# A change to a kernel

A Trainium2 kernel in raw Bass. Each change is traced through the code before it is run; then its result is given, and at the end why.

## The inputs

From the reference program:

~~~python
D_MODEL = 1024
BATCH = 1
SEQ = 256
DEPTH = 2
HEAD_DIM = 64
MLA_HEADS = 6
MLA_NOPE = 64
MLA_ROPE = 32
MLA_V = 64
MLA_QK = MLA_NOPE + MLA_ROPE
Q_LORA = 256
KV_LORA = 128
SWA_HEADS = 6
SWA_KV_HEADS = 2
SWA_GROUP = SWA_HEADS // SWA_KV_HEADS
WINDOW = 128
SB_HEADS = 4
BLOCK = 128
NUM_BUCKETS = 32
MAX_DISTANCE = 128
D_FF = 2816
ROPE_THETA = 10000.0
EPS = 1e-6
MLA_WIDTH = MLA_HEADS * MLA_V
SWA_WIDTH = SWA_HEADS * HEAD_DIM
SB_WIDTH = SB_HEADS * HEAD_DIM
D_MIX = MLA_WIDTH + SWA_WIDTH + SB_WIDTH
IN_SIZES = (Q_LORA, KV_LORA, MLA_ROPE,
            SWA_HEADS * HEAD_DIM, SWA_KV_HEADS * HEAD_DIM, SWA_KV_HEADS * HEAD_DIM,
            3 * SB_HEADS * HEAD_DIM)
D_IN = Q_LORA + KV_LORA + MLA_ROPE + (SWA_HEADS + 2 * SWA_KV_HEADS) * HEAD_DIM + 3 * SB_HEADS * HEAD_DIM
RET_HEADS = D_MODEL // 128
RET_QK_DIM = 64
RET_V_DIM = 128
RET_QK = RET_HEADS * RET_QK_DIM
RET_V = RET_HEADS * RET_V_DIM
CHUNK = 128
ROPE_BASE = 10000.0
POOL_WINDOWS = (2, 4, 8, 16)
def setup_inputs(seed=0):
    out = dict(first_inputs(seed))
    for name, value in second_inputs(seed + 1).items():
        if name != "x":
            out[name + "_2"] = value
    return out
def setup_inputs(seed=0):
    import zlib
    import numpy as np
    out = dict(_drawn_inputs(seed))
    spreads = {}
    factors = {'q_a_norm': 4.73,
     'mla_q_norm': 5.117,
     'mla_k_norm': 5.285,
     'swa_q_norm': 4.613,
     'swa_k_norm': 5.065,
     'sinks': 8.0,
     'b_ada_2': 4.198,
     'norm1_2': 8.0,
     'pool_scale_2': 3.045,
     'norm2_2': 7.736,
     'final_norm_2': 2.843}
    for name, (base, spread) in spreads.items():
        noise = np.random.default_rng([zlib.crc32(name.encode()), seed]).standard_normal(out[name].shape)
        drawn = base * np.exp(spread * noise) if base else spread * noise
        out[name] = __import__('jax').numpy.asarray(drawn.astype(out[name].dtype))
    for name, factor in factors.items():
        out[name] = (out[name] * factor).astype(out[name].dtype)
    return out
~~~

## The kernel

This version passes the check below. Parts that the changes do not touch are left out, as marked.

~~~python
from contextlib import ExitStack
import math
import numpy as np
import concourse.bass as bass
from concourse import mybir
F32 = mybir.dt.float32
F32R = mybir.dt.float32r
I32 = mybir.dt.int32
BF16 = mybir.dt.bfloat16
ALU = mybir.AluOpType
ACT = mybir.ActivationFunctionType
AX = mybir.AxisListType.X
P = 128
SEQ = 256
NT = SEQ // P
D = 1024
KD = D // P
DFF = 2816
DEPTH = 2
# ... lines 20 to 40 left out
SLOT = 1024
RING = 6
PARTS = 7
STRIPS = DFF // 256
# ... lines 45 to 48 left out
FIRST_RING = 4
MOD_FIRST = [0, 9, 18, 24]
N_MOD = 30
N_GATES = 10
MOD_CHUNKS = [(2, 8), (8, 13), (13, 18), (18, 23), (23, 28), (29, 30)]
RAW_CHUNK = 28
RAW_STRIP = 4
MOD_FIRST_UNITS = 8 * MOD_CHUNKS[0][0]
# ... lines 57 to 59 left out
HALF_STEPS = {"cross": (5, (1, 4)), "silu": (5, (2, 5)), "hi": (5, (3,)), "sum": (4, (1, 3)), "made": (4, (2, 4))}
def made_by_rows(f):
    return sum(1 if g in TURNED else STRIPS for g in range(f))
# ... lines 63 to 71 left out
    return sum(not on_pe(i) and not in_raw(i) for i in range(m))
# ... lines 73 to 83 left out
C_ID, C_EYE, C_MASKW = 0, 128, 160
B_THR, B_FREQ, B_END = 334, 335, 351
C_FIRST = C_MASKW + 384
# ... lines 87 to 91 left out
C_END = C_ROPE2 + 4 * 32
C2_DECAY, C2_POOL = 0, RH * 256
C2_END = C2_POOL + 4 * 384
A_T = 0
A_S = 3072
A_X = 4608
# ... lines 98 to 118 left out
def constants():
# ... lines 120 to 135 left out
    c[:, C_EYE:C_EYE + 32] = row % 32 == np.arange(32)[None, :]
# ... lines 137 to 147 left out
    for n, w in enumerate(POOLW):
        t = np.arange(SEQ)
        m = ((t[:, None] <= t[None, :]) & (t[None, :] - t[:, None] < w)) / np.minimum(t + 1.0, w)[None, :] - np.eye(SEQ)
        c2[:, C2_POOL + 384 * n:C2_POOL + 384 * n + 256] = m[0:P, :]
        c2[:, C2_POOL + 384 * n + 256:C2_POOL + 384 * (n + 1)] = m[P:, P:]
    return c, c2
V_C1, V_C2 = 240, 248
# ... lines 155 to 163 stand in the diff
X_GROUPS = 8
# ... lines 165 to 171 stand in the diff
S_EPS = 84
WARM = (4, 1)
TRB_MERGED = (4, 6, 5, 7)
QK_BANKS = (4, 5, 2, 3, 4, 5)
STICK_BANKS = (0, 1)
# ... lines 177 to 185 left out
PREFETCH = 4
def need(eng, sem, value):
    if not isinstance(value, int) or value > 0:
        eng.wait_ge(sem, value)
def build(nc, A, out):
    with ExitStack() as ctx:
# ... lines 192 to 194 left out
        def S(name):
            if name not in sems:
                sems[name] = ctx.enter_context(nc.semaphore(name))
            return sems[name]
        raw = sb("weights_raw", [P, RING, SLOT])
# ... lines 200 to 206 left out
        con = sb("con", [P, C_END])
# ... lines 208 to 210 left out
        modc = sb("mod_cols", [P, 8 * N_MOD])
        vec = sb("vectors", [P, 3 * P])
# ... lines 213 to 218 left out
        sclA = sb("scale_cols", [P, 8])
# ... lines 220 to 229 left out
        modr = sb("mod_reduced", [P, 8])
        arena = sb("arena", [P, A_END])
        two_banks = [ctx.enter_context(nc.psum_tensor(f"banks{2 * i}", [P, 2, 512], F32)) for i in range(4)]
        bank = [two_banks[i // 2][:, i % 2, :] for i in range(8)]
# ... lines 234 to 237 left out
        ident = con[:, C_ID:C_ID + P]
# ... lines 239 to 243 left out
        hf = ar(A_T, 1024).rearrange("p (r n) -> p r n", r=4)
# ... lines 245 to 249 left out
        def made_half(f, b, j, step):
            per, first = HALF_STEPS[step]
# ... lines 252 to 254 left out
        modm = ar(A_T + 2048, 256).rearrange("p (k j) -> p k j", k=8)
# ... lines 256 to 258 left out
        xn = ar(A_X, 2048).rearrange("p (t n) -> p t n", t=NT)
# ... lines 260 to 299 left out
        phases = []
        for blk in range(2):
            for l in range(DEPTH):
                m0 = MOD_FIRST[2 * blk + l]
                if blk == 0:
# ... lines 305 to 308 left out
                    phases.append(("ffn", n, dict(f=2 * l + 1, gu=A["w_ffn2_gu"][l], down=A["w_ffn2_down"][l], g=V_NORMG + 24 * l + 16, mod=m0 + 6, half=0.5)))
                    n += UNITS_FFN
                else:
                    phases.append(("mid2", n, dict(l=l, g=V_N1 + 8 * l, mod=m0, at=mid2_units(n, l))))
                    n += UNITS_MID2 + (8 if l == 1 else 0)
                    phases.append(("ffn", n, dict(f=4 + l, gu=A["w_ffn_in_2"][l], down=A["w_ffn_out_2"][l], g=V_N2 + 8 * l, mod=m0 + 3, half=1.0)))
# ... lines 315 to 323 left out
            c, b = OUT_GROUPS[g][0][i], bank[OUT_GROUPS[g][1]]
            return c, b[:, 256 * i:256 * (i + 1)]
        total_units = n
        def sum_bank(chunk):
# ... lines 328 to 334 stand in the diff
                eng.wait_ge(S("mod_used"), taken(8 * chunk + 8))
        def mod_rows(m):
            name, layer, col = mod_source(m // 8)
            k = m % 8
            if m < MOD_FIRST_UNITS:
                return A["w_mod_first"][k * P:(k + 1) * P, col:col + D]
            return A[name][layer][col + k * P:col + (k + 1) * P, :]
# ... lines 342 to 359 stand in the diff
            return tiles[c // 2][:, c % 2:c % 2 + w, :].rearrange("p k n -> p (k n)")
        def hT_tiles(tile, dst0):
            return [tile[:, dst0 + c:dst0 + c + 2, :] for c in range(0, KD - dst0, 2)]
        def latent(c):
            src = bank[c // 2][:, 256 * (c % 2):256 * (c % 2 + 1)]
            return (src, ahi[:, 0, c, :], alo[:, 0, c, :]) if c < 2 else (src, kvhi[:, 0, :], kvlo[:, 0, :])
        raw_at = phases[-2][2]["at"]
# ... lines 367 to 371 left out
        def mod_load(eng, m):
            was = max(i for i in range(-MOD_RING, m) if (m - i) % MOD_RING == 0 and not in_raw(i))
            if m < MOD_FIRST_UNITS:
                same = [i for i in range(m) if first_home(i) == first_home(m)]
                if same:
                    eng.wait_ge(S("mod_read"), same[-1] - same[-1] // 8 + 1)
            elif on_pe(was):
                eng.wait_ge(S("mod_summed"), was // 8 + 1)
            else:
                need(eng, S("mod_used"), taken(was + 1))
            eng.dma_start(mod_tile(m), mod_rows(m)).then_inc(S(mod_sem(m)), 16)
        def first_home(m):
            return m if m < FIRST_RING + RING else (m - RING) % FIRST_RING if m < 2 * FIRST_RING + RING else m - RING
        def mod_tile(m):
            if m >= MOD_FIRST_UNITS:
                return modw[m % MOD_RING]
# ... lines 388 to 393 stand in the diff
        block = ctx.enter_context(nc.Block())
        @block.sync
        def _(sp):
            sp.dma_start(vec[:, :], A["vectors"]).then_inc(S("vec_loaded"), 16)
            sp.dma_start(ar(A_BIAS, B_END), A["pairs"]).then_inc(S("pos_loaded"), 16)
            def gu_strip(n0, w, b, pairs=(0, 1)):
                for h in pairs:
                    n = n0 + 2 * h
# ... lines 402 to 408 stand in the diff
                for u in range(2):
                    src = w[k0 + u * P:k0 + (u + 1) * P, :]
                    sp.dma_start(raw[:, slot + u, :], src).then_inc(S(f"w_loaded{slot // 2}"), 16)
            def strip_pairs(n0, w, width):
                for u in range(KD // 2):
                    nn = n0 + u
                    if u % 2 == 0:
                        sp.wait_ge(S("lo_done"), nn - RING + 2)
                    sp.dma_start(raw[:, nn % RING, 0:2 * width], w[u, :, 0:2 * width]).then_inc(S(f"w_loaded{nn % RING // 2}"), 16)
            for m in range(MOD_FIRST_UNITS):
                mod_load(sp, m)
            sp.wait_ge(S("mod_read"), 6)
            gu_strip(RING, phases[0][2]["gu"], 0, (0,))
            sp.wait_ge(S("mod_summed"), 1)
            gu_strip(RING, phases[0][2]["gu"], 0, (1,))
            for kind, n0, a in phases:
# ... lines 425 to 431 stand in the diff
                    else:
                        gu_strip(n0, a["gu"], 0)
                    for b in range(1, STRIPS):
                        c = n0 + 4 + 6 * (b - 1)
                        gu_strip(c, a["gu"], b)
                        rows_pair(c + 4, a["down"], 256 * (b - 1))
                        if b == 2 and n0 + UNITS_FFN == total_units:
                            sp.dma_start(fin, A["final_norm_2"].partition_broadcast(P)).then_inc(S("final_gain"), 16)
                    rows_pair(n0 + UNITS_FFN - 2, a["down"], 256 * (STRIPS - 1))
                elif kind == "mid1":
                    l = a["l"]
                    strip_pairs(n0, A["w_in"][l, 0], 512)
                    if l > 0:
                        sp.wait_ge(S("win_normed"), l)
                        sp.wait_ge(S("rope_gained"), l)
                        sp.wait_ge(S("sink_exp"), l)
                        for dst, src in ((gq96[:, 0, :], "mla_q_norm"), (gq96[:, 1, :], "mla_k_norm"),
                                         (gw64[:, 0, :], "swa_q_norm"), (gw64[:, 1, :], "swa_k_norm"), (sink[:, :], "sinks")):
                            sp.dma_start(dst, A[src][l].partition_broadcast(P)).then_inc(S("gains_loaded"), 16)
                    strip_pairs(n0 + 4, A["w_in"][l, 1], 512)
                    nn = n0 + 8
                    sp.wait_ge(S("lo_done"), nn - RING + 2)
                    wv = A["w_uq"][l].rearrange("(k p) n -> p k n", p=P)
                    for u in range(2):
                        dst = raw[:, (nn + u) % RING, 0:576].rearrange("p (k n) -> p k n", k=2)
                        sp.dma_start(dst, wv[:, :, 288 * u:288 * (u + 1)]).then_inc(S(f"w_loaded{nn % RING // 2}"), 16)
                    nn = n0 + 10
                    sp.wait_ge(S("lo_done"), nn - RING + 2)
                    for u in range(2):
                        sp.dma_start(raw[:, (nn + u) % RING, 0:384], A["w_ukv"][l][:, 384 * u:384 * (u + 1)])\
                            .then_inc(S(f"w_loaded{nn % RING // 2}"), 16)
                    strip_pairs(n0 + 12, A["w_in"][l, 2], W_WIN)
                    strip_pairs(n0 + 16, A["w_in"][l, 3], W_VAL)
                    for k in range(0, KD, 2):
                        nn = n0 + 20 + k
                        slot = nn % RING
                        sp.wait_ge(S("lo_done"), nn - RING + 2)
                        for u in range(2):
                            c = OUT_ROWS[k + u]
                            sp.dma_start(raw[:, slot + u, :], A["w_out"][l][P * c:P * (c + 1), :]).then_inc(S(f"w_loaded{slot // 2}"), 16)
                else:
                    l = a["l"]
                    at = a["at"]
                    for s in range(11):
                        if l == 1 and RAW_STRIP <= s < RAW_STRIP + 4:
                            nn = raw_unit(2 * (s - RAW_STRIP))
                            sp.wait_ge(S("lo_done"), nn - RING + 2)
                            for u in range(2):
                                k = 2 * (s - RAW_STRIP) + u
                                sp.dma_start(raw[:, nn % RING + u, :], mod_rows(8 * RAW_CHUNK + k))\
                                    .then_inc(S(f"w_loaded{nn % RING // 2}"), 16)
                        strip_pairs(at(4 * s), A["w_in_2"][l, s], 512)
                    for k in range(0, KD, 2):
                        if k == 4:
                            nn = at(48)
                            sp.wait_ge(S("lo_done"), nn - RING + 2)
                            for u in range(2):
                                dst = raw[:, (nn + u) % RING, 0:256].rearrange("p (g n) -> p g n", g=2)
                                sp.dma_start(dst, A["w_pool_grp_2"][l, 2 * u:2 * u + 2].rearrange("g p n -> p g n"))\
                                    .then_inc(S(f"w_loaded{nn % RING // 2}"), 16)
# ... lines 492 to 499 left out
            for h in range(2):
                c = slice(512 * h, 512 * (h + 1))
                sp.wait_ge(S("xn0_ready"), 2 * len(phases) + h + 1)
                sp.dma_start(out[0, 0:P, c], modw[0][:, c]).then_inc(S("out_stored"), 16)
            sp.wait_ge(S("out_ready"), 5)
            sp.dma_start(out[0, P:SEQ, 0:512], last_x[:, 0:512]).then_inc(S("out_stored"), 16)
            sp.wait_ge(S("out_stored"), 64)
        @block.gpsimd
        def _(pool):
# ... lines 509 to 516 left out
            def then(ins):
                steps[0] += 1
                ins.then_inc(S("pool_step"), 1)
                pool.wait_ge(S("pool_step"), steps[0])
# ... lines 521 to 555 left out
            pool.wait_ge(S("hi_done"), RING + PREFETCH)
            f = 0
            for k, (kind, _, a) in enumerate(phases, 1):
                if kind == "ffn":
                    need(pool, S("x_done"), X_DONE * (k - 1))
                    if f in loads_cond:
                        pool.dma_start(cond_row, A["conds"][cond_of(f)].partition_broadcast(P)).then_inc(S("cond_loaded"), 16)
# ... lines 563 to 569 left out
                elif kind == "mid1":
# ... lines 571 to 589 left out
                    G.tensor_tensor(kpe[:, :, 16:32], kpe_tmp[:, 1, :, 0:16], kpe_tmp[:, 1, :, 16:32], ALU.add).then_inc(S("kpe_ready"), 1)
# ... lines 591 to 603 left out
                G.tensor_tensor(x[:, 1, 0:512], x[:, 1, 0:512], xn[:, 1, 0:512], ALU.add).then_inc(S("x_late"), 1)
        @block.scalar
        def _(act):
            seq = [0]
            def then(ins):
                seq[0] += 1
                ins.then_inc(S("act_step"), 1)
# ... lines 611 to 620 stand in the diff
            nc.scalar.activation(silc[:, 0:8], vec[:, V_C1:V_C1 + 8], ACT.Silu)
            nc.scalar.activation(silc[:, 8:16], vec[:, V_C2:V_C2 + 8], ACT.Silu).then_inc(S("cond_ready"), 1)
            tr, turned = [0], [0]
            def squares(k, t, h):
                if k == 1:
# ... lines 626 to 630 left out
                c = slice(512 * h, 512 * (h + 1))
                at = stat[:, 2 * t + h:2 * t + h + 1]
                then(nc.scalar.activation(xn[:, t, c], x[:, t, c], ACT.Square, scale=D ** -0.5, accum_out=at))
# ... lines 634 to 639 left out
            def scale_x(t, c0, c1, sem):
                nc.scalar.activation(xn[:, t, c0:c1], x[:, t, c0:c1], ACT.Copy, scale=stat[:, 6 + t:7 + t]).then_inc(S(sem), 1)
            def x_scaled(a, g, first=False, parts=(0, 1)):
                act.wait_ge(S("tr_ready"), turned[0] + (4 + X_FIRST[g] // 4 * 4 if first else X_TURNED[g]))
                need(act, S("hlo_done"), tr[0] + g - 3)
                for k in parts:
                    c = 2 * ((X_FIRST[g] if first else g) % 4) + k
                    to, src = x_chunk(g, tr[0], k, first)
                    ins = nc.scalar.activation(to, src, ACT.Identity, scale=sclA[:, c:c + 1], bias=modc[:, 8 * a["mod"] + c:8 * a["mod"] + c + 1])
                ins.then_inc(S("scaled_by_act"), 1)
# ... lines 650 to 656 stand in the diff
                tr[0] += X_GROUPS
                turned[0] += 8
            def norm_stage(k, after):
                squares(k, 0, 0)
                squares(k, 0, 1)
                root(k, 0)
                for c0, c1 in ((0, 256), (512, 1024)):
                    scale_x(0, c0, c1, "xn0_ready")
# ... lines 665 to 675 left out
            def split_block0(after):
                act.wait_ge(S("scale_ready"), o_n[0])
# ... lines 678 to 709 left out
            ffn_n, x_n, o_n, mid1_n, mid2_n = [0], [0], [0], [0], [0]
# ... lines 711 to 720 left out
            def prefetch(n, first=0):
                for u in range(first, PREFETCH if n < total_units else 0):
                    hi_static(n + u, SLOT)
                nc.scalar.activation(table_col[:, :], ones_col, ACT.Sqrt)
            def first_phase(a):
                act.wait_ge(S("const_loaded"), 16)
# ... lines 727 to 735 stand in the diff
                hi_static(RING + 2, SLOT)
                x_scaled(a, 4, True)
                x_hi(4)
                hi_static(RING + 3, SLOT)
                x_hi(5)
                x_scaled(a, 6, True)
                x_hi(6)
                x_scaled(a, 7, True)
# ... lines 744 to 746 left out
            for kind, n0, a in phases:
                o_n[0] += 1
                if o_n[0] > 1:
                    norm_stage(o_n[0], (kind, n0, a))
                else:
                    first_phase(a)
                if kind == "ffn":
# ... lines 754 to 770 left out
                    def half_silu(b, j):
                        act.wait_ge(S("half_by_dve"), made_half(f, b, j, "sum"))
# ... lines 773 to 780 left out
                    if f in loads_cond:
                        act.wait_ge(S("cond_loaded"), 16 * (loads_cond.index(f) + 1))
# ... lines 783 to 827 left out
                elif kind == "mid1":
# ... lines 829 to 831 left out
                    def take(c0, c1, b, end):
                        act.wait_ge(S("mm_done"), end)
                        nc.scalar.activation(proj[:, 0, c0:c1], bank[b][:, 0:c1 - c0], ACT.Copy).then_inc(S("strip_copied0"), 1)
# ... lines 835 to 970 left out
                else:
# ... lines 972 to 993 left out
                    if m == 0:
                        act.dma_start(con2, A["con2"]).then_inc(S("const2_loaded"), 16)
# ... lines 996 to 1054 left out
            act.dma_start(out[0, P:SEQ, 512:D], last_x[:, 512:D]).then_inc(S("out_stored"), 16)
        @block.vector
        def _(dve):
            V = nc.vector
            seq = [0]
            def then(ins):
                seq[0] += 1
                ins.then_inc(S("dve_step"), 1)
                dve.wait_ge(S("dve_step"), seq[0])
            def lo_static(n, width):
                dve.wait_ge(S("hi_done"), n + 1)
                V.tensor_tensor(wlo[:, n % PARTS, 0:width], raw[:, n % RING, 0:width], whi[:, n % PARTS, 0:width].bitcast(F32),
                                ALU.subtract).then_inc(S("lo_done"), 1)
            V.memset(stat[:, 86:88], 0.0).then_inc(S("lo_done"), RING)
            V.memset(stat[:, S_EPS:S_EPS + 1], EPS).then_inc(S("constants_set"), 1)
            V.memset(stat[:, 88:92], 0.0).then_inc(S("mm_done"), RING)
            V.memset(stat[:, 92:96], 0.0).then_inc(S("hi_done"), RING)
            V.memset(zero_hi[:, :].bitcast(F32), 0.0).then_inc(S("constants_set"), 1)
            def mod_unit(m):
                mod_wait(dve, m)
                V.tensor_tensor_reduce(modw[m % MOD_RING], modw[m % MOD_RING], cond_row, 1.0, vec[:, m:m + 1], ALU.mult, ALU.add, modc[:, m:m + 1])\
# ... lines 1076 to 1094 stand in the diff
                V.tensor_tensor(reached[q % 2 if q < 4 else q - 2], posf_q[:, q0:q0 + P].unsqueeze(1).broadcast_to([P, 16, P]),
                                posf_k[:, kb, c0:c0 + 16].unsqueeze(2).broadcast_to([P, 16, P]), ALU.is_ge).then_inc(S("reached"), 1)
            def bias_take(q):
                dve.wait_ge(S("bias_summed"), q + 1)
                for g in range(4):
                    c = P * (q // 2) + 32 * g + 16 * (q % 2)
                    ins = V.tensor_reduce(bias[:, :, c:c + 16], bank[g + (4 if q < 4 else 0)][:, 0:288].rearrange("p (k q h) -> p h k q", q=3, h=WH), AX, ALU.add)
                ins.then_inc(S("bias_taken"), 1)
# ... lines 1103 to 1108 stand in the diff
                seq[0] += 1
                bias_masked.append(seq[0])
            tr, turned = [0], [0]
            cnt = {}
            def rope(tiles, cos, sin, heads, half, sem):
                tmp = ar(A_T, 4 * heads * half).rearrange("p (q h n) -> p q h n", q=4, h=heads)
                for t in range(NT):
                    x1, x2 = tiles[t][:, :, 0:half], tiles[t][:, :, half:2 * half]
                    c = cos[t].unsqueeze(1).broadcast_to([P, heads, half])
                    s = sin[t].unsqueeze(1).broadcast_to([P, heads, half])
# ... lines 1119 to 1123 left out
                    ins = V.tensor_tensor(x2, tmp[:, 2], tmp[:, 3], ALU.add)
# ... lines 1125 to 1136 left out
            def x_scale0(k):
                dve.wait_ge(S("rstd_ready"), 2 * (k - 1) + 1)
                V.tensor_scalar(xn[:, 0, 256:512], x[:, 0, 256:512], stat[:, 6:7], None, ALU.mult).then_inc(S("xn1a_ready"), 1)
            def x_scale1(k):
                dve.wait_ge(S("rstd_ready"), 2 * k)
                for c0 in (0, 256):
                    V.tensor_scalar(xn[:, 1, c0:c0 + 256], x[:, 1, c0:c0 + 256], stat[:, 7:8], None, ALU.mult).then_inc(S("xn1a_ready"), 1)
            def x_scaled(a, g, parts=(0, 1), first=False):
                dve.wait_ge(S("tr_ready"), turned[0] + (4 + X_FIRST[g] // 4 * 4 if first else X_TURNED[g]))
                need(dve, S("hlo_done"), tr[0] + g - 3)
                for k in parts:
                    c = 2 * ((X_FIRST[g] if first else g) % 4) + k
                    to, src = x_chunk(g, tr[0], k, first)
                    ins = V.tensor_scalar(to, src, sclA[:, c:c + 1], modc[:, 8 * a["mod"] + c:8 * a["mod"] + c + 1], ALU.mult, ALU.add)
                    if k == parts[-1] and (k == 1 or g == 0):
                        ins.then_inc(S("scaled_by_dve"), 1)
# ... lines 1153 to 1159 stand in the diff
            def x_split_done():
                tr[0] += X_GROUPS
                turned[0] += 8
            def split_groups(chunks, scale=None, by_pe=True, banks=TRB, tiles=(None, None)):
                for c in range(0, chunks, 2):
# ... lines 1165 to 1170 left out
                    else:
                        for k in range(w):
                            part = slice(SEQ * k, SEQ * (k + 1))
# ... lines 1174 to 1177 left out
            def x_gated(k, end, t, h):
# ... lines 1179 to 1183 left out
                V.tensor_tensor(xn[:, t, c], bank[2 * t + h][:, :], gate_b[:, c], ALU.mult).then_inc(S("x_gated"), 1)
            def x_added(k, t, h):
                dve.wait_ge(S("x_gated"), X_PARTS * (k - 1) + 2 * t + h + 1)
                c = slice(512 * h, 512 * (h + 1))
                V.tensor_tensor(x[:, t, c], x[:, t, c], xn[:, t, c], ALU.add).then_inc(S("x_done"), 1)
# ... lines 1189 to 1192 left out
            def last_boundary(k, end):
# ... lines 1194 to 1203 left out
                V.tensor_tensor(modw[0][:, 512:D], x[:, 0, 512:D], fin[:, 512:D], ALU.mult).then_inc(S("out_ready"), 1)
# ... lines 1205 to 1215 left out
            def boundary(k, end, after, ready):
# ... lines 1217 to 1233 left out
                if after is not None:
                    x_scaled(after[2], 0, (0,))
                    x_scaled(after[2], 1)
# ... lines 1237 to 1247 left out
                if after is not None:
                    x_scaled(after[2], 5)
                    x_low(4)
                    x_scaled(after[2], 7)
                    x_low(5)
                    x_low(6)
                    x_low(7)
# ... lines 1255 to 1261 stand in the diff
                V.scalar_tensor_tensor(sclA[:, :], sc, 1.0, vec[:, a["g"]:a["g"] + 8], ALU.add, ALU.mult).then_inc(S("scale_ready"), 1)
                dve.wait_ge(S("scale_ready"), scales[0])
            dve.wait_ge(S("vec_loaded"), 16)
            dve.wait_ge(S("pos_loaded"), 16)
            V.tensor_copy(posf_q, pos_q)
# ... lines 1267 to 1269 left out
            V.tensor_tensor(stat[:, S_GC:S_GC + 2], vec[:, V_GQ:V_GQ + 2], vec[:, V_GK:V_GK + 2], ALU.mult)
# ... lines 1271 to 1276 left out
            dve.wait_ge(S("const_loaded"), 16)
            bias_take(0)
            bias_reach(2)
            bias_take(1)
            x_stats(1, 0)
            x_scale0(1)
            bias_reach(3)
# ... lines 1284 to 1302 stand in the diff
                    x_low(2)
                    x_low(3)
                    lo_static(n0 + 2, SLOT)
                    x_low(4)
                    x_scaled(a, 5, first=True)
# ... lines 1308 to 1313 left out
                after = phases[phase[0]] if phase[0] < len(phases) else None
                if kind == "ffn":
# ... lines 1316 to 1329 left out
                    def half_sum(b, j):
                        dve.wait_ge(S("half_by_act"), made_half(f, b, j, "cross"))
                        V.tensor_tensor(sum_t[:, j], half_banks(j)[:, :, 0:256], cross_t[:, j], ALU.add).then_inc(S("half_by_dve"), 1)
# ... lines 1333 to 1351 left out
                    if f in loads_cond:
                        dve.wait_ge(S("cond_row_ready"), loads_cond.index(f) + 1)
# ... lines 1354 to 1406 left out
                elif kind == "mid1":
# ... lines 1408 to 1410 left out
                    def take(c0, c1, b, end):
                        dve.wait_ge(S("mm_done"), end)
                        V.tensor_copy(proj[:, 1, c0:c1], bank[b][:, 0:c1 - c0]).then_inc(S("strip_copied1"), 1)
# ... lines 1414 to 1418 left out
                    V.tensor_copy(latg[:, 2:3], vec[:, V_KVA + l:V_KVA + l + 1]).then_inc(S("dve_step"), 1)
# ... lines 1420 to 1424 left out
                    V.tensor_scalar(stat[:, 10:12], stat[:, 10:12], 1.0 / KVL, EPS, ALU.mult, ALU.add).then_inc(S("lat_ms"), 1)
# ... lines 1426 to 1458 left out
                    V.tensor_tensor(qr[:, :, :, 16:32], turn[:, 1, :, :, 0:16], turn[:, 1, :, :, 16:32], ALU.add).then_inc(S("heads_normed"), 1)
# ... lines 1460 to 1469 left out
                    V.tensor_scalar(stat[:, 32:56], stat[:, 32:56], 1.0 / MQK, EPS, ALU.mult, ALU.add).then_inc(S("head_ms"), 1)
                    units(16, 17, 2 * W_VAL)
                    if m == 0:
                        dve.wait_ge(S("const_loaded"), 32)
# ... lines 1474 to 1529 left out
                    for h in range(12):
# ... lines 1531 to 1544 left out
                        if h in (0, 1):
# ... lines 1546 to 1548 left out
                            V.tensor_tensor(wq[:, h], wq[:, h], root.unsqueeze(2).broadcast_to([P, 8, HD]), ALU.mult).then_inc(S("win_scaled"), 1)
# ... lines 1550 to 1569 left out
                        if h == 7:
# ... lines 1571 to 1573 left out
                            for t in range(NT):
                                V.tensor_tensor(mix[:, t, 0:384].rearrange("p (h n) -> p h n", n=64), bank[4 + t][:, 0:384].rearrange("p (h n) -> p h n", n=64),
                                                rs[:, t, 0:MH].unsqueeze(2).broadcast_to([P, MH, 64]), ALU.mult).then_inc(S("mla_out"), 1)
# ... lines 1577 to 1580 left out
                        if h == 11:
                            dve.wait_ge(S("max_ready"), 12 * (m + 1))
                            V.tensor_tensor(esink.rearrange("p (h t) -> p h t", t=NT), nmax[:, 12:24].rearrange("p (h t) -> p h t", t=NT),
                                            sink[:, :].unsqueeze(2).broadcast_to([P, WH, NT]), ALU.add).then_inc(S("sink_added"), 1)
# ... lines 1585 to 1594 left out
                    for t in range(NT):
                        V.tensor_tensor(mix[:, t, 384:768].rearrange("p (h n) -> p h n", n=64), bank[6 + t][:, 0:384].rearrange("p (h n) -> p h n", n=64),
                                        rs[:, t, MH:12].unsqueeze(2).broadcast_to([P, WH, 64]), ALU.mult).then_inc(S("win_out"), 1)
                    out_lo(1)
                    dve.wait_ge(S("sqm_ready"), m + 1)
                    V.tensor_scalar(stat[:, S_MIX + 4:S_MIX + 6], stat[:, S_MIX + 4:S_MIX + 6], 1.0 / 384, EPS, ALU.mult, ALU.add).then_inc(S("mix_ms"), 1)
# ... lines 1601 to 1611 left out
                else:
# ... lines 1613 to 1664 left out
                    V.tensor_scalar(stat[:, 8:24], stat[:, 8:24], 1.0 / RV, EPS, ALU.mult, ALU.add).then_inc(S("ret_ms"), 1)
# ... lines 1666 to 1707 left out
                    for h in range(2):
# ... lines 1709 to 1716 left out
                        V.tensor_tensor(gates[:, :, c], gates[:, :, c], gates[:, :, cp], ALU.add).then_inc(S("merged_ready"), 1)
# ... lines 1718 to 1729 left out
        def _(pe):
# ... lines 1731 to 1804 left out
            def mod_unit(m):
                chunk, k = m // 8, m % 8
# ... lines 1807 to 1811 left out
                ins.then_inc(S("mod_summed" if k == 7 else "mod_read"), 1)
# ... lines 1813 to 1824 left out
            def transposes(src, chunks, banks=TRB, halves=None, first=0):
                for c in range(first, chunks, 2):
                    if halves is not None and c % 4 == 0:
                        halves(c // 4)
                    for k in range(c, min(c + 2, chunks)):
                        for t in range(NT):
                            ins = T.transpose(bank[banks[c // 2]][:, 256 * (k - c) + P * t:256 * (k - c) + P * (t + 1)],
                                              src[:, t, P * k:P * (k + 1)], ident)
# ... lines 1833 to 1836 left out
            def gate_turn(chunk, b=MB):
                chunk_is_ready(pe, chunk)
                T.transpose(bank[b][0:8, 256:384], modc[:, 8 * chunk:8 * chunk + 8], ident).then_inc(S("gate_turned"), 1)
            ph, ffn_n, mid1_n, mid2_n = [0], [0], [0], [0]
            pe.wait_ge(S("constants_set"), 2)
            def x_turn(t, pairs, k):
                for j in pairs:
                    if t == 0 and j != 1:
                        pe.wait_ge(S("xn0_ready"), 2 * (k - 1) + min(j, 1) + 1)
                    elif t == 0:
                        pe.wait_ge(S("xn1a_ready"), 3 * (k - 1) + 1)
                    elif j < 2:
# ... lines 1849 to 1860 stand in the diff
                    slot = (n + u) % PARTS
                    pe.wait_ge(S("hi_done"), n + u + 1)
                    for src, sem in ((hhi, "hhi_done"), (hlo, "hlo_done")):
                        for t in range(NT):
                            pe.wait_ge(S(sem), tr[0] + 2 * u + t + 1)
                            for c in range(2):
                                T.matmul(bank[banks[t]][:, :], src[:, 2 * u + c, P * t:P * (t + 1)], whi[:, slot, 512 * c:512 * (c + 1)],
                                         start=sem == "hhi_done" and u == 0 and c == 0, stop=False)
                    pe.wait_ge(S("lo_done"), n + u + 1)
                    for t in range(NT):
                        for c in range(2):
                            ins = T.matmul(bank[banks[t]][:, :], hhi[:, 2 * u + c, P * t:P * (t + 1)], wlo[:, slot, 512 * c:512 * (c + 1)],
                                           start=False, stop=u == 3 and c == 1)
                    ins.then_inc(S("mm_done"), 1)
                tr[0] += X_GROUPS
            def first_strip(n, banks, k):
                for g in range(X_GROUPS):
                    t, u = divmod(X_FIRST[g] if k == 1 else g, 4)
                    if t == 0:
                        pe.wait_ge(S("lo_done"), n + u + 1)
                    o, tok = bank[banks[t]][:, :], slice(P * t, P * (t + 1))
# ... lines 1882 to 1891 left out
                    if turns:
                        x_turn(1, (1,), k)
# ... lines 1894 to 1898 left out
                    if k > 1 and t == 0 and u == 3:
                        x_turn(1, (2, 3), k)
                tr[0] += X_GROUPS
            for kind, n0, a in phases:
                ph[0] += 1
                strip_banks = gu_banks(0) if kind == "ffn" else (0, 1)
                if ph[0] == 1:
                    pe.wait_ge(S("cond_ready"), 1)
                    for u in range(MOD_FIRST_UNITS):
# ... lines 1908 to 1918 stand in the diff
                    x_turn(0, (2, 3), ph[0])
                    first_strip(n0, strip_banks, ph[0])
                if kind == "ffn":
                    f = ffn_n[0]
# ... lines 1923 to 1950 left out
                    for b in range(1, STRIPS if f in TURNED else 1):
                        c = n0 + 4 + 6 * (b - 1)
                        for j in range(2):
                            if b > 1:
                                pe.wait_ge(S("half_by_dve"), made_half(f, b - 1, j, "sum"))
# ... lines 1956 to 1958 left out
                            if b == GATE_TURN and j == 0:
                                pe.wait_ge(S("half_by_dve"), made_half(f, b - 1, 1, "sum"))
# ... lines 1961 to 1966 left out
                    for b in range(1, 1 if f in TURNED else STRIPS):
# ... lines 1968 to 1977 left out
                        if f == 0 and b == 1:
                            bias_pass(5)
                            pe.wait_ge(S("const_loaded"), 32)
                        gate_up(c, 3, 4)
                        if f == 0 and b == 1:
                            pe.wait_ge(S("bias_taken"), 6)
# ... lines 1984 to 2189 left out
                else:
# ... lines 2191 to 2193 left out
                    def copied(s):
                        pe.wait_ge(S("strip2_copied0"), 11 * m + s + 1)
                        if s in by_dve:
                            pe.wait_ge(S("strip2_copied1"), 5 * m + by_dve.index(s) + 1)
# ... lines 2198 to 2271 left out
                    for g in range(4):
                        b, c0 = bank[6 + g // 2], 256 * (g % 2)
# ... lines 2274 to 2336 left out
INPUTS = ["x", "c", "positions", "rel_bias", "norm_g", "w_mod", "b_mod", "w_ffn1_gu", "w_ffn1_down", "w_in", "q_a_norm",
# ... lines 2338 to 2340 left out
VECTORS = [(0, "b_mod"), (144, "b_ada_2"), (V_C1, "c"), (V_C2, "c_2"), (V_NORMG, "norm_g"), (V_N1, "norm1_2"), (V_N2, "norm2_2"),
# ... lines 2342 to 2344 left out
    for at, name in VECTORS:
        v = np.asarray(inputs[name]).reshape(-1, P)
        rows[at:at + len(v)] = v
    for at, name in ((V_GQ, "mla_q_norm"), (V_GK, "mla_k_norm")):
# ... lines 2349 to 2351 left out
def strips_of(w, at, widths):
    laid = np.zeros((DEPTH, len(widths), KD // 2, P, SLOT), np.float32)
# ... lines 2354 to 2356 left out
def gate_up_units(w, at):
    laid = w.reshape(DEPTH, KD // 2, 2, P, 2, STRIPS, 256).transpose(0, 5, 1, 3, 2, 4, 6).reshape(DEPTH, STRIPS, KD // 2, P, SLOT)
    by_half = w.reshape(DEPTH, 2, 4, P, 2, STRIPS, 2, P).transpose(0, 5, 6, 1, 3, 2, 4, 7).reshape(DEPTH, STRIPS, 4, P, SLOT)
    laid = np.array(laid)
# ... lines 2361 to 2367 left out
def pair_columns(inputs):
    pos = np.asarray(inputs["positions"])[0].astype(np.int32)
    rel = np.asarray(inputs["rel_bias"])
    by_group = np.repeat(pos.reshape(NT, 4, NBUCKET).transpose(1, 0, 2).reshape(4, NT * NBUCKET), NBUCKET, axis=0)
    ints = np.concatenate([pos.reshape(NT, P).T, np.tile(pos[None], (P, 1)), by_group], axis=1)
# ... lines 2373 to 2377 left out
    return np.concatenate([np.ascontiguousarray(ints).view(np.float32), np.tile(rel, (4, 1)), np.tile(below, (4, 1)),
                           np.tile(np.array(thr, np.float32)[:, None], (4, 1)), np.tile(freq[None], (P, 1))], axis=1)
def kernel(**inputs):
# ... lines 2381 to 2383 left out
    arrays, A = {}, {}
    con, con2 = constants()
    laid = {k: inputs[k] for k in INPUTS if k not in ("positions", "rel_bias") and k not in [name for _, name in VECTORS]}
    laid["w_in"] = strips_of(np.asarray(inputs["w_in"])[:, :, in_columns()], [0, 512, 1024, 1024 + W_WIN], [512, 512, W_WIN, W_VAL])
# ... lines 2388 to 2394 stand in the diff
    laid["vectors"], laid["pairs"] = vector_columns(inputs), pair_columns(inputs)
    for name, a in list(laid.items()) + [("con", con), ("con2", con2)]:
        a = np.ascontiguousarray(a)
        arrays["in_" + name] = a
        A[name] = nc.dram_tensor("in_" + name, a.shape, mybir.dt.from_np(a.dtype), kind="ExternalInput").ap()
    out = nc.dram_tensor("out_0", (1, SEQ, D), F32, kind="ExternalOutput").ap()
    build(nc, A, out)
    r = run_bass_kernel_spmd(nc, [arrays], core_ids=[0])
    return r.results[0]["out_0"]
~~~

## The check

Each version is built for the chip and then run in the instruction-level simulator with its race detector on. The run must end, and the outputs must be finite and agree with the reference within bounds. A version can fail by a data race, a semaphore race, a deadlock, NaN or inf, wrong values, a read of memory that it has not written, or a refusal by the build. The simulator fills memory that was never written with NaN and refuses most reads of bytes that still belong to an earlier tile. The race detector takes semaphore waits and drains, with what follows from them, as order. Queue order serves between TensorE's matmuls and transposes, except in the row-tile case below; on another engine it does not order a compute instruction's write after an earlier compute instruction's read, whatever the distance. It also counts as data races, when nothing orders them, two engines on one PSUM bank and 32-partition quadrant, reads included; two matmuls from different row tiles of one tiling mode into one bank and quadrant; and two Pool instructions in which different Q7 cores both read or both write the same 16 partitions, the cores being counted from each operand's start partition. A wait on an engine's compute instruction covers its earlier compute instructions. Most reads of SBUF or PSUM bytes last written under another tensor's name are refused, padding included.

## Change 1, to the kernel above

~~~diff
--- before.py
+++ after.py
@@ -155,9 +155,9 @@
 V_NORMG = 256
 V_N1, V_N2, V_ON = V_NORMG + 48, V_NORMG + 64, V_NORMG + 80
 V_QA, V_KVA, V_PS = V_NORMG + 96, V_NORMG + 100, V_NORMG + 102
-BIAS_AFTER = (2, 4, 8, 10)
+BIAS_AFTER = (2, 4, 8, 9)
 MOD_AHEAD = 12
-X_TURN_AFTER = 9
+X_TURN_AFTER = (8, 12)
 TRB = (6, 7, 4, 5)
 X_PARTS = 4
 X_DONE = 4
@@ -165,7 +165,7 @@
 X_BY_ACT = (0, 2, 3, 4, 6)
 X_BY_DVE = (0, 1, 5, 7)
 X_AT = ((6, 0), (7, 0), (4, 0), (4, 256), (6, 0), (7, 0), (4, 0), (5, 0))
-X_BY_ACT_FIRST = (1, 4, 6, 7)
+X_BY_ACT_FIRST = (0, 1, 4, 6, 7)
 X_FIRST = (0, 4, 1, 5, 2, 6, 3, 7)
 X_AT_FIRST = ((0, 0), (0, 256), (1, 0), (1, 256), (7, 0), (6, 0), (6, 256), (7, 256))
 X_TURNED = (1, 2, 4, 4, 5, 6, 7, 8)
@@ -328,7 +328,7 @@
             return 2 + chunk
         def chunk_is_ready(eng, chunk):
             if chunk < MOD_CHUNKS[0][0]:
-                eng.wait_ge(S("mod_stored"), chunk + 1)
+                eng.wait_ge(S("mod_stored"), 1)
             elif chunk == RAW_CHUNK:
                 eng.wait_ge(S("lo_done"), raw_unit(7) + 1)
             else:
@@ -342,18 +342,25 @@
         def x_group(g, i):
             t, j = divmod(X_FIRST[g] if i == 0 else g, 4)
             return hf[:, (i + g) % 4, :].rearrange("p (k n) -> p k n", k=2), (slice(2 * j, 2 * j + 2), slice(P * t, P * (t + 1)))
+        def x_block(pair, k, first):
+            if pair == 0 and k == 1:
+                return (1, 384) if first else (5, 256)
+            if pair == 3 and k == 1 and first:
+                return 0, P
+            b, c0 = (X_AT_FIRST if first else X_AT)[pair]
+            return b, c0 + P * k
         def x_chunk(g, i, k, first):
-            b, c0 = X_AT_FIRST[X_FIRST[g]] if first else X_AT[g]
-            if g == 0 and k == 1 and not first:
-                return hf[:, i % 4, P:2 * P], bank[5][:, 256:384]
-            return hf[:, (i + g) % 4, P * k:P * (k + 1)], bank[b][:, c0 + P * k:c0 + P * (k + 1)]
+            b, c0 = x_block(X_FIRST[g] if first else g, k, first)
+            return hf[:, (i + g) % 4, P * k:P * (k + 1)], bank[b][:, c0:c0 + P]
         def x_is_scaled(eng, k, g):
             if k == 1:
-                by = [i for i in range(X_GROUPS) if (i in X_BY_ACT_FIRST) == (g in X_BY_ACT_FIRST)]
-                eng.wait_ge(S("scaled_by_act" if g in X_BY_ACT_FIRST else "scaled_by_dve"), by.index(g) + 1)
+                if g in X_BY_ACT_FIRST:
+                    eng.wait_ge(S("scaled_by_act"), X_BY_ACT_FIRST.index(g) + 1)
+                else:
+                    eng.wait_ge(S("scaled_by_dve"), (0, 2, 3, 5).index(g) + 1)
                 return
             if g in X_BY_ACT:
-                eng.wait_ge(S("scaled_by_act"), 4 + 5 * (k - 2) + X_BY_ACT.index(g) + 1)
+                eng.wait_ge(S("scaled_by_act"), 5 * (k - 1) + X_BY_ACT.index(g) + 1)
             else:
                 eng.wait_ge(S("scaled_by_dve"), 4 * (k - 1) + X_BY_DVE.index(g) + 1)
         def parts_at(tiles, c, w):
@@ -388,6 +395,13 @@
             return modw[first_home(m)] if first_home(m) < FIRST_RING else raw[:, first_home(m) - FIRST_RING, :]
         def mod_sem(m):
             return f"first_mod_loaded{first_home(m)}" if m < MOD_FIRST_UNITS else f"mod_loaded{m % MOD_RING}"
+        def raw_wait(eng, n):
+            slot = n % RING
+            if n < RING + PREFETCH:
+                home = FIRST_RING + slot
+                eng.wait_ge(S(f"first_mod_loaded{home}"), 16 * (sum(first_home(m) == home for m in range(MOD_FIRST_UNITS)) + 1))
+            else:
+                eng.wait_ge(S(f"w_loaded{slot // 2}"), 32 * (n // RING - (slot < PREFETCH)))
         def mod_wait(eng, m):
             same = [i for i in range(m + 1) if mod_sem(i) == mod_sem(m) and not in_raw(i)]
             eng.wait_ge(S(mod_sem(m)), 16 * len(same))
@@ -402,7 +416,8 @@
                     slot = n % RING
                     sp.wait_ge(S("lo_done"), n - RING + 2)
                     for u in range(2):
-                        sp.dma_start(raw[:, slot + u, :], w[b, 2 * h + u]).then_inc(S(f"w_loaded{slot // 2}"), 16)
+                        loaded = f"first_mod_loaded{FIRST_RING + slot + u}" if n < RING + PREFETCH else f"w_loaded{slot // 2}"
+                        sp.dma_start(raw[:, slot + u, :], w[b, 2 * h + u]).then_inc(S(loaded), 16)
             def rows_pair(n, w, k0):
                 slot = n % RING
                 sp.wait_ge(S("lo_done"), n - RING + 2)
@@ -425,7 +440,7 @@
                 if kind == "ffn":
                     if n0 == RING:
                         sp.wait_ge(S("mod_summed"), 2)
-                        sp.dma_start(con[:, C_FIRST:], A["con"][:, C_FIRST:]).then_inc(S("const_loaded"), 16)
+                        sp.dma_start(con[:, C_MASKW:], A["con"][:, C_MASKW:]).then_inc(S("const_loaded"), 16)
                         for dst, src in ((gq96[:, 0, :], "mla_q_norm"), (gq96[:, 1, :], "mla_k_norm"),
                                          (gw64[:, 0, :], "swa_q_norm"), (gw64[:, 1, :], "swa_k_norm"), (sink[:, :], "sinks")):
                             sp.dma_start(dst, A[src][0].partition_broadcast(P)).then_inc(S("gains_loaded"), 16)
@@ -611,10 +626,10 @@
                 act.wait_ge(S("act_step"), seq[0])
             def hi_static(n, width):
                 slot = n % RING
-                act.wait_ge(S(f"w_loaded{slot // 2}"), 32 * (n // RING))
+                raw_wait(act, n)
                 need(act, S("mm_done"), n - PARTS + 1)
                 nc.scalar.activation(whi[:, n % PARTS, 0:width], raw[:, slot, 0:width], ACT.Copy).then_inc(S("hi_done"), credit(n))
-            act.dma_start(con[:, 0:C_FIRST], A["con"][:, 0:C_FIRST]).then_inc(S("const_loaded"), 16)
+            act.dma_start(con[:, 0:C_MASKW], A["con"][:, 0:C_MASKW]).then_inc(S("const_loaded"), 16)
             act.dma_start(x[:, :, :], A["x"][0].rearrange("(t p) n -> p t n", p=P)).then_inc(S("x_loaded"), 16)
             act.wait_ge(S("constants_set"), 1)
             act.wait_ge(S("vec_loaded"), 16)
@@ -650,7 +665,7 @@
             def x_hi(g):
                 src, at = x_group(g, tr[0])
                 x_is_scaled(act, o_n[0], g)
-                if g == 0 and o_n[0] > 1:
+                if g == 0:
                     act.wait_ge(S("scaled_by_dve"), 4 * (o_n[0] - 1) + 1)
                 nc.scalar.activation(hhi[:, at[0], at[1]], src, ACT.Copy).then_inc(S("hhi_done"), 1)
             def x_split_done():
@@ -727,9 +742,12 @@
                 nc.scalar.activation(table_col[:, :], ident[:, 0:1], ACT.Silu)
                 hi_static(RING, SLOT)
                 act.wait_ge(S("scale_ready"), 1)
+                act.wait_ge(S("mod_stored"), 2)
+                x_scaled(a, 0, True, (1,))
                 x_hi(0)
                 x_scaled(a, 1, True)
                 x_hi(1)
+                act.wait_ge(S("mod_stored"), 3)
                 hi_static(RING + 1, SLOT)
                 x_hi(2)
                 x_hi(3)
@@ -1076,19 +1094,20 @@
                     .then_inc(S("mod_used"), 1)
             def raw_mod_unit(k):
                 n, m = raw_unit(k), 8 * RAW_CHUNK + k
-                dve.wait_ge(S(f"w_loaded{n % RING // 2}"), 32 * (n // RING))
+                raw_wait(dve, n)
                 V.tensor_tensor_reduce(raw[:, n % RING, :], raw[:, n % RING, :], cond_row, 1.0, vec[:, m:m + 1], ALU.mult, ALU.add, modc[:, m:m + 1])\
                     .then_inc(S("lo_done"), 1)
             def mod_units(units):
                 for m in units:
                     mod_unit(m)
-            def mod_store(chunk):
-                dve.wait_ge(S("mod_summed"), chunk + 1)
-                at = slice(8 * chunk, 8 * (chunk + 1))
-                eye = con[:, C_EYE:C_EYE + 32].unsqueeze(1).broadcast_to([P, 8, 32])
-                then(V.tensor_tensor(modm[:, :, :], bank[sum_bank(chunk)][:, 0:256].rearrange("p (k j) -> p k j", k=8), eye, ALU.mult))
-                then(V.tensor_reduce(modr[:, :], modm[:, :, :], AX, ALU.add))
-                V.tensor_tensor(modc[:, at], modr[:, :], vec[:, at], ALU.add).then_inc(S("mod_stored"), 1)
+            def mod_store(chunk, k0=0, k1=8):
+                nth = 1 - chunk
+                dve.wait_ge(S("mod_summed"), nth + 1)
+                at = slice(8 * chunk + k0, 8 * chunk + k1)
+                eye = con[:, C_EYE:C_EYE + 32].unsqueeze(1).broadcast_to([P, k1 - k0, 32])
+                then(V.tensor_tensor(modm[:, k0:k1, :], bank[sum_bank(nth)][:, 32 * k0:32 * k1].rearrange("p (k j) -> p k j", j=32), eye, ALU.mult))
+                then(V.tensor_reduce(modr[:, k0:k1], modm[:, k0:k1, :], AX, ALU.add))
+                V.tensor_tensor(modc[:, at], modr[:, k0:k1], vec[:, at], ALU.add).then_inc(S("mod_stored"), 1)
             def bias_reach(q):
                 need(dve, S("bias_summed"), q - 1)
                 q0, kb, c0 = (0, P, P)[q // 2], (0, 0, 1)[q // 2], 16 * (q % 2)
@@ -1103,6 +1122,7 @@
             bias_masked = []
             def bias_mask(c0, c1):
                 dve.wait_ge(S("bias_taken"), 6)
+                dve.wait_ge(S("const_loaded"), 32)
                 V.scalar_tensor_tensor(bias[:, :, c0:c1], bias[:, :, c0:c1], HD ** 0.5,
                                        con[:, C_MASKW + c0:C_MASKW + c1].unsqueeze(1).broadcast_to([P, WH, c1 - c0]), ALU.mult, ALU.add)\
                     .then_inc(S("dve_step"), 1)
@@ -1153,7 +1173,7 @@
             def x_low(g):
                 src, at = x_group(g, tr[0])
                 x_is_scaled(dve, scales[0], g)
-                if g == 0 and scales[0] > 1:
+                if g == 0:
                     dve.wait_ge(S("scaled_by_dve"), 4 * (scales[0] - 1) + 1)
                 dve.wait_ge(S("hhi_done"), tr[0] + g + 1)
                 V.tensor_tensor(hlo[:, at[0], at[1]], src, hhi[:, at[0], at[1]].bitcast(F32), ALU.subtract).then_inc(S("hlo_done"), 1)
@@ -1255,7 +1275,8 @@
                     x_split_done()
             scales = [0]
             def scale_cols(a):
-                chunk_is_ready(dve, a["mod"])
+                if a["mod"] > 0:
+                    chunk_is_ready(dve, a["mod"])
                 chunk_is_ready(dve, a["mod"] + 1)
                 sc = modc[:, 8 * (a["mod"] + 1):8 * (a["mod"] + 2)]
                 scales[0] += 1
@@ -1284,19 +1305,22 @@
             bias_take(2)
             x_stats(1, 1)
             x_scale1(1)
-            mod_store(0)
+            mod_store(1)
+            scale_cols(phases[0][2])
             bias_take(3)
-            mod_store(1)
+            mod_store(0, 0, 2)
             phase = [0]
             ffn_n, mid1_n, mid2_n = [0], [0], [0]
             for kind, n0, a in phases:
                 phase[0] += 1
                 if phase[0] == 1:
-                    scale_cols(a)
-                    x_scaled(a, 0, first=True)
-                    x_scaled(a, 2, first=True)
+                    dve.wait_ge(S("mod_stored"), 2)
+                    x_scaled(a, 0, (0,), first=True)
+                    mod_store(0, 2, 8)
+                    dve.wait_ge(S("mod_stored"), 3)
                     x_low(0)
                     lo_static(n0, SLOT)
+                    x_scaled(a, 2, first=True)
                     x_low(1)
                     x_scaled(a, 3, first=True)
                     lo_static(n0 + 1, SLOT)
@@ -1849,12 +1873,10 @@
                         pe.wait_ge(S("xn1a_ready"), 3 * (k - 1) + j + 2)
                     else:
                         pe.wait_ge(S("xn1b_ready"), k)
-                    b, c0 = (X_AT_FIRST if k == 1 else X_AT)[4 * t + j]
                     for i in range(2):
                         c = 2 * j + i
-                        if k > 1 and t == 0 and c == 1:
-                            b, c0 = 5, P
-                        ins = T.transpose(bank[b][:, c0 + P * i:c0 + P * (i + 1)], xn[:, t, P * c:P * (c + 1)], ident)
+                        b, c0 = x_block(4 * t + j, i, k == 1)
+                        ins = T.transpose(bank[b][:, c0:c0 + P], xn[:, t, P * c:P * (c + 1)], ident)
                     ins.then_inc(S("tr_ready"), 1)
             def opening_strip(n, banks):
                 for u in range(4):
@@ -1908,11 +1930,12 @@
                         mod_unit(u)
                         if u in BIAS_AFTER:
                             bias_pass(BIAS_AFTER.index(u))
-                        if u == X_TURN_AFTER:
+                        if u == X_TURN_AFTER[0]:
                             pe.wait_ge(S("const_loaded"), 16)
                             x_turn(0, range(4), 1)
-                    pe.wait_ge(S("bias_taken"), len(BIAS_AFTER))
-                    x_turn(1, range(4), 1)
+                        if u == X_TURN_AFTER[1]:
+                            pe.wait_ge(S("bias_taken"), len(BIAS_AFTER))
+                            x_turn(1, range(4), 1)
                     keep_warm(WARM[0])
                     opening_strip(n0, strip_banks)
                 else:
@@ -2388,7 +2411,7 @@
     laid["w_in_2"] = strips_of(np.asarray(inputs["w_in_2"]), range(0, D_IN2, 512), [512] * (D_IN2 // 512))
     for name in ("w_ffn1_gu", "w_ffn2_gu", "w_ffn_in_2"):
         laid[name] = gate_up_units(np.asarray(inputs[name]), {"w_ffn1_gu": (0, 2), "w_ffn2_gu": (1, 3), "w_ffn_in_2": (4, 5)}[name])
-    laid["w_mod_first"] = np.asarray(inputs["w_mod"])[0, :, 0:2 * D]
+    laid["w_mod_first"] = np.roll(np.asarray(inputs["w_mod"])[0, :, 0:2 * D], D, axis=1)
     for name in ("w_mod", "w_ada_2"):
         laid[name] = np.asarray(inputs[name]).transpose(0, 2, 1)
     laid["conds"] = np.stack([np.asarray(inputs["c"])[0], np.asarray(inputs["c_2"])[0]])
~~~

### Trace

**Step 1. Hunks in order.**
- BIAS_AFTER's last entry goes from 10 to 9. X_TURN_AFTER becomes (8, 12). X_BY_ACT_FIRST gains group 0.
- `chunk_is_ready` for chunks 0 and 1 waits `mod_stored` >= 1.
- `x_block` moves two 128-column blocks between banks 0 and 1. `x_is_scaled` is recounted.
- `raw_wait` and `gu_strip` move units 6 to 9 onto `first_mod_loaded4..7`.
- The `con` split moves from C_FIRST to C_MASKW, and `bias_mask` waits `const_loaded` 32.
- ACT takes part 1 of group 0 and waits `mod_stored` 2, then 3.
- `mod_store` takes a column range and `nth = 1 - chunk`. `scale_cols` skips chunk 0 when mod is 0.
- The DVE opening is reordered: part of chunk 0's store comes after the first `x_scaled`.
- PE runs x_turn(1) inside the mod loop. `w_mod_first` is rolled by D.

**Step 2. The roll.** `w_mod_first` has 2D columns, so a roll by D swaps the halves. Units 0..7 now carry the old chunk 1 and finish at `mod_summed` 1. mod_store(1) has nth 0 and reads `bank[sum_bank(0)]` = bank 2, adding vec 8:16. mod_store(0, ...) has nth 1, waits `mod_summed` 2, and reads bank 3, adding vec 0:2 and then 2:8. The slices 32*k0:32*k1 are 0:64 and 64:256, with shapes [P,2,32] and [P,6,32]. The values pair correctly.

**Step 3. mod_stored.** Three increments: 1 for the scale chunk, 2 for shift columns 0 and 1, 3 for columns 2..7. `scale_cols` needs only modc 8:16, so 1 is enough. ACT g=0 part 1 uses column 1 and g=1 (pair 4) uses columns 0 and 1, both after 2. ACT's g=4 onwards follows the wait for 3. DVE's g=2 uses columns 2 and 3, after its own wait for 3. Could `modr` be overwritten while the previous add reads it? `scale_cols` waits `mod_stored` 1 between the first and second stores, and the second and third touch disjoint columns. Closed.

**Step 4. Scaled counts.** ACT in phase 1: groups 0, 1, 4, 6, 7, five increments, so `5 * (k - 1)` holds for k = 2. DVE: 0, 2, 3, 5, four increments; the tuple (0, 2, 3, 5) matches. Group 0 is split, and `x_hi(0)` and `x_low(0)` wait for both engines: `scaled_by_act` 1 and `scaled_by_dve` 1.

**Step 5. x_block.** First pass: pair 0 at (0,0) and (1,384); pair 1 at (0,256), (0,384); pair 2 at (1,0), (1,128); pair 3 at (1,256), (0,128). No overlap. Readers of bank 0: DVE g=0 part 0 and g=2, then ACT g=6 part 1. Is ACT's later read ordered? ACT's x_hi(2) waits `scaled_by_dve` 2, which is g=2, before it reaches g=6. Bank 1 is read by ACT alone. Bank 6 is DVE's (g=3, 5), and bank 7 is ACT's (g=1, 7). The t=0 groups wait `tr_ready` 4 and the t=1 groups wait 8, so PE's transposes into those banks are finished.

**Step 6. raw_wait.** n=6: slot 0, home 4, used by m=4 only, so the wait is 32: 16 from the mod load and 16 from the weight. n=7, 8, 9 go likewise with homes 5, 6, 7. n=10: slot 4, 32*1 on w_loaded2. n=12: slot 0, 32*(2-1), the first increment of w_loaded0 now being n=12's. The weights for homes 4 and 5 are issued after `mod_read` 6, and those for 6 and 7 after `mod_summed` 1, so the PE's wait for 16 has passed before the second increment begins. These counts agree.

**Step 7. Constants and deadlock.** C_EYE ends at 160 = C_MASKW, so the early DMA carries identity and eye. The mask columns come with the second DMA, which `bias_mask` awaits. At u=12 PE waits `bias_taken` 4. DVE's take(3) needs mod_store(1) (`mod_summed` 1, at u=7), scale_cols and bias_pass(3) (u=9). All of these come earlier, so there is no cycle.

**Step 8. Bank 3 after the store was split.** In the old order both mod_store calls completed before `scale_cols`, so anything gated on `scale_ready` also followed the bank 3 read. Now DVE issues `x_scaled(a, 0, (0,), first=True)` and only then `mod_store(0, 2, 8)`, which reads bank 3 columns 64:256. What may PE be doing? After u=15 it runs `keep_warm` (body left out) and `opening_strip(n0, strip_banks)`, whose waits are printed: `hi_done` n+1, then `hhi_done` 1 for t=0 and `hhi_done` 2 for t=1, each followed by matmuls into `bank[banks[t]]`. `hlo_done` is awaited only after both.

`hhi_done` 1 comes from x_hi(0), which waits `scaled_by_act` 1 and `scaled_by_dve` 1. `hhi_done` 2 comes from x_hi(1), after ACT's g=1. ACT's `mod_stored` 3 wait stands after x_hi(1). So neither increment implies that DVE's bank 3 read has finished: `scaled_by_dve` 1 is attached to the instruction before it.

**Step 9. Which banks does the opening strip use?** `gu_banks` is left out. In phase 1, DVE and ACT read banks 0, 1, 6 and 7 for later groups while the strip is already open, so those are excluded. In later ffn phases X_AT occupies banks 4 to 7 during `first_strip`, which uses the same `gu_banks(0)`. Called with the same argument, it is left with banks 2 and 3. The mid phases use (0, 1), and the down sums gated from `bank[2 * t + h]` fit banks 0..3 too. This is an inference from printed uses, not a printed definition, but a strong one.

With banks (2, 3) PE's t=1 matmul writes bank 3 columns 0:512 with start, all 128 partitions, while DVE reads bank 3. The Trainium skill's PSUM page says that a TensorE write and a VectorE read on one bank and quadrant at once are a collision, and that ordering must come from semaphores. None covers this pair. The order (3, 2) would be worse, since t=0 needs only `hhi_done` 1.

**Step 10. Other places.** `modm` at A_T + 2048 lies outside `hf` (A_T to A_T + 1024), so ACT's writes into `hf` do not touch it. ACT's new group 0 write waits `mod_stored` 2, which follows bias_take(3). The placement of `reached` is left out.

**Step 11. Weighing.** Swapped columns, counts, ring waits and transposed blocks all close. What remains is the late read of bank 3 by `mod_store(0, 2, 8)` against the opening strip's matmuls, with the `mod_stored` 3 wait absent from the path to `hhi_done` 2. A race detector reports it whatever the timing. Overwritten shift values would be the consequence, but the race is met first. The doubt is the unseen `gu_banks` and `keep_warm`. The forecast is a data race on PSUM.

Verdict before the run: it fails with a data race (chance of passing: 23 in 100).

### Result

The version failed with a data race.

~~~text
PsumBankConflict: PSUM bank conflict (core 0): PE WRITE(banks2) and the earlier DVE READ(banks2) both use PSUM bank 3, partitions 0-31, and nothing orders them: the earlier instruction is DVE instruction #49 and engine PE is only synchronized with DVE instructions through #48.
Prior Instruction I-5506 : DVE TensorTensor wait:S[mod_summed]>=2 out=[dt.float32@arena_set+2112:[[15360, 128], [1, 192]]] in=[dt.float32@banks2_set+576:[[1024, 128], [1, 192]], dt.float32@con_set+128:[[2080, 128], [0, 6], [1, 32]]] op=AluOpType.mult  update:S[dve_step]++1
Current Instruction I-9582 :  PE Matmult wait:S[hhi_done]>=2 out=[dt.float32@banks2_set+512:[[1024, 128], [1, 512]]] in=[dt.float32r@weights_hi_set+6144:[[7168, 128], [1, 512]], dt.float32r@hT_set+128:[[4096, 128], [1, 128]]] start_tensor_calc=True stop_tensor_calc=False tile_size=(128, 128) tile_position=(0, 0) 
~~~

## Trying a fix

Steps 8 and 9 found this fault. I-5506, DVE #49, is the multiply of `mod_store(0, 2, 8)`, reading bank 3; I-9582 is the opening strip's t=1 matmul. `hhi_done` 2 covers DVE only through #48, `x_scaled`. PE needs `mod_stored` 3 before the strip.

~~~diff
--- before.py
+++ after.py
@@ -1938,4 +1938,5 @@
                             x_turn(1, range(4), 1)
                     keep_warm(WARM[0])
+                    pe.wait_ge(S("mod_stored"), 3)
                     opening_strip(n0, strip_banks)
                 else:
~~~

The third `mod_stored` increment follows the multiply that reads bank 3, so the wait orders every opening-strip write after it. DVE reaches that increment using only `mod_summed` 2, `tr_ready` 4 and `bias_taken` work, all issued by PE before the wait, so no cycle arises. The count of three increments is fixed by the printed calls. The remaining risk is a second fault in left-out lines, such as arena reuse or unprinted readers of `w_loaded`; passing is likelier than not. Chance of passing: 77 in 100.

The patched version passed the check.

The run confirms that `pe.wait_ge(S("mod_stored"), 3)` orders PE behind the bank 3 read and that no further fault shows in the simulator; the patched version was not run on a chip. The word "only" in the try's account of DVE's path is too strong: before the third increment DVE also waits for `const_loaded` 16, for ACT's `rms_ready` and for other inputs. The patched run ended, so these waits close no cycle either. The patch cures the fault. It adds slightly more order than needed: the strip's first two matmuls, those of `hhi` for t=0 and u=0, now wait too. The wait could instead stand inside `opening_strip`, before its first t=1 matmul.

## Why change 1 failed

The deciding rule comes from the message and from the Trainium skill's PSUM page: different engines on one bank and quadrant need a semaphore between them. In the kernel before the change both stores preceded `scale_cols`, and ACT waited `scale_ready` before any `x_hi`. The page says that overlap raises `PSUM_COLLISION` and spoils reads, and this write, if it comes first, also overwrites the sums that DVE has yet to read, so the results on a chip can be wrong. Whether the two overlap in time on a chip was not tested.

The trace in hindsight. The forecast of a data race was right, and step 8 decided it. Step 9 inferred banks 2 and 3 for the opening strip because `gu_banks` is left out; the message settles that t=1 uses bank 3. `keep_warm` stays unseen, but it did not order the pair. The placement of `reached`, left open in step 10, is not shown by the message; the patched version passed with it unchanged.

To carry over. When a PSUM evacuation is split and part of it moves behind an increment that releases other engines, follow back the waits that precede the next access to that bank and quadrant by another engine, and check that they cover the last moved read.
